# A change to a kernel

A Trainium2 kernel in raw Bass. Each change is traced through the code before it is run; then its result is given, and at the end why.

## The inputs

From the reference program:

~~~python
D_MODEL = 2048
BATCH = 1
SEQ = 256
DEPTH = 1
DEC_BATCH = 8
DEC_SEQ = 8
PAST_LEN = 256
PAGE_SIZE = 128
F32 = jnp.float32
N_META = 16
RMS_EPS = 1e-6
M_H = 4
M_DK = 128
M_DV = 256
M_CHUNK = 64
F_BIAS_INIT = 3.0
A_H = 8
A_DH = 128
IDX_H = 16
IDX_D = 64
TOPK_MAX = 256
Q_BLOCK = 128
REL_BUCKETS = 32
REL_MAX_DIST = 128
PEER_H = 8
PEER_DQ = 256
N_KEYS = 128
N_EXPERTS = N_KEYS * N_KEYS
PEER_TOPK = 16
PEER_BLOCK = 128
IN_SPLITS = (M_H * M_DK, M_H * M_DK, M_H * M_DV, M_H * M_DV, M_H, M_H,
             A_H * A_DH, A_H * A_DH, A_H * A_DH, IDX_H * IDX_D, IDX_D, IDX_H)
P_IN = sum(IN_SPLITS)
MIX = M_H * M_DV + A_H * A_DH
kernel_name = 'mlstm_dsa_peer_hybrid_step'
_drawn_inputs = setup_inputs
def setup_inputs(seed: int = 0) -> dict:
    key = jax.random.key(seed)
    ks = jax.random.split(key, 24)
    n_pages = PAST_LEN // PAGE_SIZE
    n_used = DEC_BATCH * n_pages
    n_pool = n_used + max(1, n_used // 4)
    def nrm(k, shape, s):
        return jax.random.normal(k, shape, F32) * s
    page_table = jax.random.permutation(ks[8], n_pool)[:n_used].reshape(DEC_BATCH, n_pages).astype(jnp.int32)
    return {
        'x_prompt': nrm(ks[0], (BATCH, SEQ, D_MODEL), 1.0),
        'x_sample': nrm(ks[1], (DEC_BATCH, DEC_SEQ, D_MODEL), 1.0),
        'cache_k': nrm(ks[2], (DEPTH, n_pool, PAGE_SIZE, A_H, A_DH), 1.0),
        'cache_v': nrm(ks[3], (DEPTH, n_pool, PAGE_SIZE, A_H, A_DH), 1.0),
        'cache_kidx': nrm(ks[4], (DEPTH, n_pool, PAGE_SIZE, IDX_D), 1.0),
        'state_C': nrm(ks[5], (DEPTH, DEC_BATCH, M_H, M_DK, M_DV), 0.1),
        'state_n': nrm(ks[6], (DEPTH, DEC_BATCH, M_H, M_DK), 0.1),
        'state_m': nrm(ks[7], (DEPTH, DEC_BATCH, M_H), 1.0),
        'page_table': page_table,
        'meta_tokens': nrm(ks[9], (N_META, D_MODEL), 1.0),
        'rel_bias': nrm(ks[10], (REL_BUCKETS, A_H), 0.5),
        'final_norm_g': 1.0 + nrm(ks[11], (D_MODEL,), 0.02),
        'norm1_g': 1.0 + nrm(ks[12], (DEPTH, D_MODEL), 0.02),
        'w_in': nrm(ks[13], (DEPTH, D_MODEL, P_IN), D_MODEL ** -0.5),
        'b_i': nrm(ks[14], (DEPTH, M_H), 0.1),
        'b_f': F_BIAS_INIT + nrm(ks[15], (DEPTH, M_H), 0.1),
        'mh_norm_g': 1.0 + nrm(ks[16], (DEPTH, M_H * M_DV), 0.02),
        'w_out': nrm(ks[17], (DEPTH, MIX, D_MODEL), MIX ** -0.5),
        'norm2_g': 1.0 + nrm(ks[18], (DEPTH, D_MODEL), 0.02),
        'peer_wq': nrm(ks[19], (DEPTH, D_MODEL, PEER_H * PEER_DQ), D_MODEL ** -0.5),
        'peer_k1': nrm(ks[20], (DEPTH, PEER_H, N_KEYS, PEER_DQ // 2), (PEER_DQ // 2) ** -0.5),
        'peer_k2': nrm(ks[21], (DEPTH, PEER_H, N_KEYS, PEER_DQ // 2), (PEER_DQ // 2) ** -0.5),
        'peer_u': nrm(ks[22], (DEPTH, N_EXPERTS, D_MODEL), D_MODEL ** -0.5),
        'peer_v': nrm(ks[23], (DEPTH, N_EXPERTS, D_MODEL), PEER_H ** -0.5),
    }
def setup_inputs(seed=0):
    import zlib
    import numpy as np
    out = dict(_drawn_inputs(seed))
    spreads = {}
    factors = {'final_norm_g': 8.423, 'b_f': 8.0, 'mh_norm_g': 3.107, 'norm2_g': 3.274}
    for name, (base, spread) in spreads.items():
        noise = np.random.default_rng([zlib.crc32(name.encode()), seed]).standard_normal(out[name].shape)
        drawn = base * np.exp(spread * noise) if base else spread * noise
        out[name] = __import__('jax').numpy.asarray(drawn.astype(out[name].dtype))
    for name, factor in factors.items():
        out[name] = (out[name] * factor).astype(out[name].dtype)
    return out
~~~

## The kernel

This version passes the check below. Parts that the changes do not touch are left out, as marked.

~~~python
from contextlib import ExitStack
import numpy as np
import concourse.bass as bass
from concourse import mybir
ALU = mybir.AluOpType
ACT = mybir.ActivationFunctionType
F32 = mybir.dt.float32
I32 = mybir.dt.int32
U32 = mybir.dt.uint32
FR = mybir.dt.float32r
AX_X = mybir.AxisListType.X
P = 128
D = 2048
KC = D // P
META, SEQ, SB, ST = 16, 256, 8, 8
TP = META + SEQ
TS = SB * ST
T = TP + TS
N = SEQ + TS
MH, DK, DV = 4, 128, 256
AH, DH = 8, 128
IH, ID = 16, 64
TOPK_P = 64
PAST, PAGE = 256, 128
TOPK_S = (PAST + ST) // 4
KS = PAST + ST
QW = AH * ST // 2
QG = AH // 2 * (QW + ST)
HS = TS // 2
NK = 128
PH, PK = 8, 16
BUCKETS = 32
EPS = 1e-6
NEG = -1.0e30
GONE = -3.0e38
C_MQ, C_MK, C_MV, C_MO = 0, 512, 1024, 2048
C_IG, C_FG = 3072, 3076
C_AQ, C_AK, C_AV, C_IQ, C_IK, C_IW = 3080, 4104, 5128, 6152, 7176, 7240
J_MQ, J_MK, J_MV, J_MO, J_AQ, J_AK, J_AV, J_IQ = 0, 4, 8, 16, 24, 32, 40, 48
NJ = 56
TILES = NJ + 2
SLOTS = [*range(J_IQ, J_IQ + 8)]
for pair in range(2):
    SLOTS += [J_MQ + 2 * pair, J_MQ + 2 * pair + 1, J_MK + 2 * pair, J_MK + 2 * pair + 1, *range(J_MV + 4 * pair, J_MV + 4 * pair + 4)]
SLOTS += [*range(J_MO, J_MO + 8), *range(J_AQ, J_IQ)]
HEAD_FIRST = 18
IX_FIRST = 34
NO_META = {*range(J_MQ, J_MQ + 4), *range(J_MO, J_MO + 8), *range(J_AQ, J_AQ + 8), *range(J_IQ, J_IQ + 8)}
NAT = [(0, 128), (128, 128), (256, 16), (TP, TS)]
XTILES = [(0, 128), (128, 128), (256, 80)]
# ... lines 51 to 56 stand in the diff
RING = KC - len(HELD)
SEEN = (META + P, TP)
SINCE = (0, 112, 240)
SCORE_AT = (0, 256, 400, 416)
SAMPLE_ORDER = (0, 4, 1, 5, 2, 6, 3, 7)
SAMPLE_BANK = {0: 0, 1: 0, 4: 1, 5: 1, 2: 2, 3: 2, 6: 3, 7: 3}
HD = 1024
HSTEPS = 6
POINTS_B = 2 * KC + 3 + 4 + 2 * KC + 1 + 8
LD = 256
SMALL_LOADS = 11
SM = 100
IROWS = MH + IH
def bucket_of(rel):
    rel = np.maximum(rel, 0)
    half = BUCKETS // 2
    nf = np.maximum(rel, 1).astype(np.float32)
    scale = np.float32(np.log(128 / half))
    large = half + (np.log(nf / np.float32(half)).astype(np.float32) / scale * np.float32(BUCKETS - half)).astype(np.int32)
    return np.where(rel < half, rel, np.minimum(large, BUCKETS - 1))
def head_row_at(h):
    return QW * (h // 2) + ST * (h % 2)
def constants():
    p = np.arange(P)
    out = {}
    out["ident"] = np.eye(P)
    out["ones"] = np.ones((P, P))
    out["iota"] = np.tile(np.arange(P), (P, 1))
    s = np.arange(TP)
    out["causal_p"] = np.stack([np.where(s[None] <= META + 128 * i + p[:, None], 0, NEG) for i in range(2)], 1).reshape(P, -1)
    t = META + np.arange(SEQ)
    out["decay_p"] = np.stack([np.where(c + p[:, None] <= t[None], 0, NEG) for c, _ in NAT[:3]], 1).reshape(P, -1)
    r = np.arange(TS)
    same = r[:, None] // ST == r[None] // ST
    out["decay_s"] = np.where(same & (r[:, None] <= r[None]), 0, NEG)
    ks = np.arange(KS)
    out["causal_s"] = np.where(ks[None] <= PAST + (r % ST)[:, None], 0, NEG)
    out["head_row"] = (np.arange(MH)[:, None, None] == np.arange(MH)[None, :, None]).repeat(P, 2).reshape(MH, -1)
    out["spread_h"] = np.arange(IROWS)[:, None] - MH == (p // ST)[None]
    out["same_t"] = (p % ST)[:, None] == np.tile(np.arange(ST), SB)[None]
    ht = np.arange(QW)
    out["pick_b"] = ((r // ST)[:, None, None] == np.arange(SB)[None, :, None]) & ((r % ST)[:, None, None] == (ht % ST)[None, None])
# ... lines 99 to 103 left out
    at, packed, col = {}, [], 0
    for name, a in out.items():
        at[name] = (col, a.shape)
# ... lines 107 to 109 left out
def plan_jobs():
# ... lines 111 to 113 left out
    early = [(key, n % 8) for n, key in enumerate(jobs)] + [(("gcols",), 4), (("bias", 0), 5), (("bias", 1), 6)] + [(("bt", h), 4 + h % 4) for h in range(AH)]
# ... lines 115 to 133 left out
    jobs = early + [(key, n % 8) for n, key in enumerate(jobs)]
# ... lines 135 to 150 left out
    order, home, turn, used = {}, {}, {}, [0] * 8
    for n, (key, b) in enumerate(jobs):
        order[key], home[key], turn[key] = n, b, used[b]
        used[b] += 1
    return order, home, turn
def build(nc, a, o, consts, const_at):
# ... lines 157 to 159 left out
    def at(name, offset, shape, dt=F32):
        return nc.alloc_sbuf_tensor_at(name, shape, dt, offset=base + offset, align_bytes=4)
    def sem(name):
        return ctx.enter_context(nc.semaphore(name))
    UV_DR = a["peer_uv"]
    ROUNDS = [PH * PK, PH * PK, PH * PK // 2]
    FIRST = [0, PH * PK, 2 * PH * PK]
    TOTAL = sum(ROUNDS)
    COLS = [P, P, TS]
    def tile_of(r):
        t = 0 if r < FIRST[1] else 1 if r < FIRST[2] else 2
        return t, r - FIRST[t]
    APART = tuple(range(3, PH * PK - 4, 4))
# ... lines 173 to 191 left out
    def tail_sync(sp, out):
# ... lines 193 to 213 left out
        def broadcast(dst, src, done):
            sp.dma_start(dst[:], bass.AP(tensor=src.tensor, offset=src.offset, ap=[[0, P], [1, D]])).then_inc(S[done], 16)
        sp.wait_ge(S["qpad_done"], SB)
        full_rows(a["w_out"][0], 0, range(1))
        sp.wait_ge(S["knew_done"], SB)
        full_rows(a["w_out"][0], 0, range(1, 3))
        take(sp, ("sL", SB - 1))
        full_rows(a["w_out"][0], 0, range(3, 6))
        xp, xs = a["x_prompt"][0], a["x_sample"].rearrange("b t d -> (b t) d")
        yp, ys = o["y_prompt"][0], o["y_sample"].rearrange("b t d -> (b t) d")
        take(sp, ("sP", SB - 1))
        full_rows(a["w_out"][0], 0, range(6, KC // 2))
        evacuated(sp, ("sT2",))
        sp.dma_start(h1[0][:], xp[0:P]).then_inc(S["xr_in"], 16)
        full_rows(a["w_out"][0], 0, range(KC // 2, KC))
        broadcast(g2, a["norm2_g"][0], "g2_in")
        full_rows(a["peer_wq"][0], 1, range(KC // 2))
        sp.dma_start(kT12[:], a["keys"].rearrange("d (n k) -> d n k", n=2 * PH)).then_inc(S["keys_in"], 16)
        full_rows(a["peer_wq"][0], 1, range(KC // 2, KC))
        take(sp, ("wq", 0, 3))
        sp.dma_start(h1[1][:], xp[P:2 * P]).then_inc(S["xr_in"], 16)
        for n in range(2):
            sp.dma_start(h1[2][TS * n:TS * n + TS, :], xs).then_inc(S["xr_in"], 16)
        weight_rows(a["w_out"][0], 2)
        weight_rows(a["peer_wq"][0], 3)
        broadcast(gf, a["final_norm_g"], "gf_in")
        for t in range(2):
            sp.wait_ge(S["y_done"], t + 1)
            out(yp[P * t:P * t + P], h1[t][:])
        for d in range(4):
            part = slice(512 * d, 512 * d + 512)
            sp.wait_ge(S["y_done"], 3 + d)
            out(ys[:, part], h1[2][0:TS, part])
    def tail_tensor(pe, open_bank, close, flip):
        def add_rows(r):
            t, j = tile_of(r)
            w = COLS[t]
            if r in APART:
                return
            if j == 0:
                if t == 0:
                    banks_idle(pe, ("pS", 0, 3), range(4, 8))
                elif t == 1:
                    banks_idle(pe, ("pS", 2, 3), range(4))
                elif t == 2:
                    pe.wait_ge(S["y_done"], 1)
            if t and j == 0:
# ... lines 261 to 267 stand in the diff
                for d in range(4):
                    pe.matmul(accs[t][d][0:w, :], ident[:, 0:w], h1[t][:, 512 * d:512 * d + 512], start=False, stop=False, skip_group_check=True)
            for d in range(4):
                mm = pe.matmul(accs[t][d][0:w, :], diag[(sums_by(r) - 1) % ND][:, 0:w], rows_in[r % NG][:, D + 512 * d:D + 512 * d + 512],
                               start=(r == 0), stop=last, skip_group_check=True)
            mm.then_inc(S["acc_done"], 1)
        def sample_turn():
            b = open_bank(("sT2",))
            evacuated(pe, ("sO",))
            for c in range(AH // 2):
                mm = flip(b[:, c * P:(c + 1) * P], outS[:, c * DH:(c + 1) * DH], P)
            close(mm)
        def query(t, q, what):
            b = open_bank((what, t, q))
            evacuated(pe, (("wq" if what == "qt" else "qt"), t, q))
            for n in range(4):
                part = slice((4 * q + n) * P, (4 * q + n + 1) * P)
                if what == "qt":
                    mm = flip(b[:, n * P:(n + 1) * P], qqn[t][:, part], P)
                else:
                    mm = pe.matmul(b[:, n * P:(n + 1) * P], x2T[t][:, 4 * q + n, :], kT12[:, 4 * q + n, :], start=True, stop=True)
            close(mm)
        def first_query(k):
            if k == KC - 4:
                query(0, 0, "qt")
            elif k == KC - 3:
                pe.wait_ge(S["keys_in"], 16)
                query(0, 0, "pS")
            elif k == KC - 2:
                query(0, 1, "qt")
        def product(part, lhs, beside):
            key = ("wo", "wq")[part % 2]
            if part < 2:
                outs = [open_bank((key, 0, d)) for d in range(4)]
                if part == 0:
                    pe.wait_ge(S["lhs_lo"], 1)
                def cell(k, d):
                    n = KC * part + k
                    pe.wait_ge(S["wk_lo"], n + 1)
                    cols = slice(512 * d, 512 * d + 512)
                    pe.matmul(outs[d][:], lh[:, k, :], wfh[n % NH][:, cols], start=(k == 0), stop=False)
                    pe.matmul(outs[d][:], ll[:, k, :], wfh[n % NH][:, cols], start=False, stop=False)
                    mm = pe.matmul(outs[d][:], lh[:, k, :], wfl[n % NF][:, cols], start=False, stop=(k == KC - 1))
# ... lines 311 to 389 left out
        while done[0] < TOTAL:
# ... lines 391 to 400 left out
    def tail_scalar(act, link):
        def exp_gate(t, h):
            act.wait_ge(S["best_done"], PH * t + h + 1)
# ... lines 404 to 414 left out
        def one_gelu(r):
            t, j = tile_of(r)
# ... lines 417 to 420 left out
            if t < 2:
                act.wait_ge(S["gate_done"], PH * t + j // PK + 1)
# ... lines 423 to 440 left out
        def project(g, beside):
            tiles = ((0,), (1, 2))[g]
            def squares_of(t, d):
                evacuated(act, ("wo", t, d))
                part = slice(512 * d, 512 * d + 512)
# ... lines 446 to 482 left out
            if g == 0:
                for n in range(KC + 2, 2 * KC):
                    weight_high(act, n)
                for q, what in ((0, "wq"), (1, "wq"), (0, "qt"), (0, "pS"), (1, "qt"), (2, "wq"), (3, "wq"),
                                (1, "pS"), (2, "qt"), (3, "qt"), (2, "pS"), (3, "pS")):
                    if what == "wq":
                        evacuate((what, 0, q), qqn[0][:, 512 * q:512 * q + 512])
                    else:
                        evacuate((what, 0, q), (x2T if what == "qt" else sc)[0][:, 4 * q:4 * q + 4, :])
                return
            else:
                for f in range(2):
                    for _ in range(KC):
                        beside()
                    if f == 0:
                        act.wait_ge(S["e_done"], PH)
                    for t in tiles:
                        for d in range(2 * f, 2 * f + 2):
                            evacuate(("wq", t, d), qqn[t][:, 512 * d:512 * d + 512])
            beside()
            for t in tiles:
                for q, what in ((0, "qt"), (1, "qt"), (0, "pS"), (2, "qt"), (1, "pS"), (3, "qt"), (2, "pS"), (3, "pS")):
                    evacuate((what, t, q), (x2T if what == "qt" else sc)[t][:, 4 * q:4 * q + 4, :])
                    if what == "pS":
                        beside()
        project(0, lambda: None)
        exp_gate(0, 0)
        point, done = [0], [0]
        gate_at = {HSTEPS * h - 1: (0, h) for h in range(1, PH)}
        for t in (1, 2):
            gate_at.update({POINTS_B + HSTEPS * (PH * (t - 1) + h) + 5: (t, h) for h in range(PH)})
        def beside():
            point[0] += 1
            while done[0] < min(rounds_by(point[0]), TOTAL):
                one_gelu(done[0])
                done[0] += 1
            if point[0] in gate_at:
                exp_gate(*gate_at[point[0]])
        project(1, beside)
        while done[0] < TOTAL:
            beside()
        nc.scalar.activation(nst[0][:, 6:7], ident[:, 0:1], ACT.Sqrt)
        row_squares(2)
        row_root(2)
    def tail_pool(pool):
        take(pool, ("wq", 0, 3))
        for t in range(3):
            if t == 2:
                pool.wait_ge(S["c_rows"], 1)
            ids = expert2 if t == 2 else expert[t]
            for j in range(ROUNDS[t]):
                r = FIRST[t] + j
                if t < 2 and j % PK == 0:
                    pool.wait_ge(S["e_done"], PH * t + j // PK + 1)
# ... lines 537 to 543 stand in the diff
        def top_pair(tops, places, src):
            link(nc.vector.max(tops[:, 0:8], src))
            link(nc.vector.max_index(places[:, 0:8], tops[:, 0:8], src))
        def next_pair(tops, places, src):
            link(nc.vector.match_replace(src, tops[:, 0:8], src, GONE))
            link(nc.vector.max(tops[:, 8:16], src))
            link(nc.vector.max_index(places[:, 8:16], tops[:, 8:16], src))
        def key_of(n):
            link(nc.vector.tensor_tensor(equal[:], rows3(placef[:, n, :]), cols3(iota[:, 0:PK]), ALU.is_equal))
            link(nc.vector.tensor_tensor(equal[:], equal[:], cols3(bestf[:, n, :]), ALU.mult))
            link(nc.vector.tensor_reduce(slot[:, n, :], equal[:], AX_X, ALU.add))
        def head_step(t, h, u):
            if u < 2:
                if h % 2 == 0 and u == 0:
                    evacuated(dve, ("pS", t, h // 2))
                top_pair(best[:, u, :], besti[:, u, :], sc[t][:, 2 * h + u, :])
                next_pair(best[:, u, :], besti[:, u, :], sc[t][:, 2 * h + u, :])
            elif u == 2:
                link(nc.vector.tensor_tensor(cand[:].rearrange("p (k j) -> p k j", k=PK), rows3(best[:, 0, :]), cols3(best[:, 1, :]), ALU.add))
                link(nc.vector.tensor_copy(bestf[:], besti[:]))
                top_pair(sums, pair, cand[:])
            elif u == 3:
                next_pair(sums, pair, cand[:])
                nc.vector.tensor_tensor(gate[t][:, h, :], sums[:], sums[:, 0:1].to_broadcast([P, PK]), ALU.subtract).then_inc(S["best_done"], 1)
                link(nc.vector.tensor_scalar(place[:, 0, :], pair[:], 4, None, ALU.logical_shift_right))
                link(nc.vector.tensor_scalar(place[:, 1, :], pair[:], 15, None, ALU.bitwise_and))
                link(nc.vector.tensor_copy(placef[:], place[:]))
            elif u == 4:
# ... lines 572 to 578 stand in the diff
        def halves():
            dve.wait_ge(S["e_done"], PH * 3)
            dve.wait_ge(S["gate_done"], PH * 3)
            flat = gate[2][:].rearrange("p h k -> p (h k)")
# ... lines 583 to 589 stand in the diff
            dve.wait_ge(S["sums_sq"], t + 1)
            link(nc.vector.tensor_reduce(yst[0:w, 0:1], ssq[0:w, 0:4], AX_X, ALU.add))
            nc.vector.tensor_scalar(ssq[0:w, 0:1], yst[0:w, 0:1], 1.0 / D, EPS, ALU.mult, ALU.add).then_inc(S["sums_ms"], 1)
        def row_out(t):
            w = COLS[t]
            dve.wait_ge(S["sums_rms"], t + 1)
            link(nc.vector.reciprocal(yst[0:w, 1:2], ssq[0:w, 0:1]))
            dve.wait_ge(S["gf_in"], 16)
            for d in range(4):
                part = slice(512 * d, 512 * d + 512)
                ins = nc.vector.scalar_tensor_tensor(h1[t][0:w, part], accs[t][d][0:w, :], yst[0:w, 1:2], gf[0:w, part], ALU.mult, ALU.mult)
                if t == 2 or d == 3:
# ... lines 602 to 608 stand in the diff
            n = APART.index(r)
            dve.wait_ge(S["weight_done"], r + 1)
            if n:
                dve.wait_ge(S["apart_done"], n)
            nc.vector.scalar_tensor_tensor(h1[0][:], rows_in[r % NG][:, D:2 * D], dots[0][:, r:r + 1], h1[0][:], ALU.mult, ALU.add).then_inc(S["apart_done"], 1)
        def row_work(r):
            t, j = tile_of(r)
            if t and j == 1:
                row_mean(t - 1)
            if t and j == 2:
                row_out(t - 1)
        def project(g, beside):
            tiles = ((0,), (1, 2))[g]
            def add_input(t, d):
                part = slice(512 * d, 512 * d + 512)
                b = take(dve, ("wo", t, d))
                give(nc.vector.tensor_tensor(h1[t][:, part], h1[t][:, part], b[:], ALU.add), ("wo", t, d))
            if g == 0:
                for n in range(2, KC):
                    weight_low(dve, n)
                    if n == 5:
                        samples_twice()
            dve.wait_ge(S["xr_in"], 64 if g else 16)
            if g == 0:
                for d in range(2):
                    add_input(0, d)
                weight_low(dve, KC)
                for d in range(2, 4):
                    add_input(0, d)
            else:
                for f in range(2):
                    for _ in range(KC):
                        beside()
                    for t in tiles:
                        for d in range(2):
                            add_input(t, 2 * f + d)
            beside()
            dve.wait_ge(S["norm_sq"], g + 1)
            for t in tiles:
                link(nc.vector.tensor_reduce(nst[t][:, 5:6], nst[t][:, 0:4], AX_X, ALU.add))
                ins = nc.vector.tensor_scalar(nst[t][:, 4:5], nst[t][:, 5:6], 1.0 / D, EPS, ALU.mult, ALU.add)
            ins.then_inc(S["norm_ms"], 1)
# ... lines 651 to 653 left out
            for t in tiles:
                link(nc.vector.reciprocal(nst[t][:, 5:6], nst[t][:, 4:5]))
                for q in range(4):
                    part = slice(512 * q, 512 * q + 512)
                    nc.vector.scalar_tensor_tensor(x2n[t][:, part], h1[t][:, part], nst[t][:, 5:6], g2[:, part], ALU.mult, ALU.mult).then_inc(S["x2n_done"], 1)
# ... lines 659 to 670 left out
        def samples_twice():
            evacuated(dve, ("sT2",))
            link(nc.vector.tensor_tensor(ident2[:], ident[:, 0:TS], ident[:, TS:P], ALU.add))
# ... lines 674 to 681 left out
        left = [(0, h, u) for h in range(1, PH) for u in range(HSTEPS)]
        def beside():
            point[0] += 1
            last = min(rounds_by(point[0]), TOTAL)
# ... lines 686 to 699 left out
        for t in (1, 2):
            left += [(t, h, u) for h in range(PH) for u in range(HSTEPS)]
# ... lines 702 to 705 left out
        while done[0] < TOTAL:
# ... lines 707 to 709 left out
    with ctx:
# ... lines 711 to 715 left out
        small = 7232
# ... lines 717 to 719 left out
        xnat = at("xnat", PR, [P, 3, D])
# ... lines 721 to 727 left out
        g1 = at("g1", 8192, [P, D])
        squares = at("squares", 16384, [P, D])
# ... lines 730 to 767 left out
        bi = at("bi", small, [MH, 1])
        bf = at("bf", small + 4, [MH, 1])
        m0 = at("m0", small + 8, [MH, SB])
        pages = at("pages", small + 40, [1, SB * 2], I32)
        nrow = at("nrow", small + 104, [SB * MH, P])
        relb = at("relb", small + 616, [BUCKETS, AH])
        npr = at("npr", small + 648, [P, MH])
        nsa = at("nsa", small + 664, [P, SB * MH])
# ... lines 776 to 802 left out
        kT = [at(f"kT{s}", o_, [P, AH, KS]) for s, o_ in enumerate((NR, 113408, PR + 14528))]
        pz = at("pz", 96768, [P, 2, AH, 2 * HS - ST])
        vpage = [at(f"vpage{s}", o_, [P, 2, AH * DH]) for s, o_ in enumerate((PR + 6336, NR + 8448, PR + 22976, PR + 14528))]
# ... lines 806 to 810 left out
        scoreS = at("scoreS", 134752, [TS, KS])
        keepS = at("keepS", TS0 + 2304, [TS, KS])
        biasS = at("biasS", 133696, [P, KS])
        top8S = at("top8S", TS0 + 3360, [P, 8])
        logitS = [at(f"logitS{s}", AV + 2304 + s * 1056, [P, KS]) for s in range(2)]
        stS = at("stS", AV + 4416, [P, 4])
        outS = at("outS", 8192, [P, AH * DH // 2])
        h1 = [at(f"h1_{n}", 8192 + 8192 * n, [P, D]) for n in range(3)]
        rows_in = [at(f"rows_in{n}", 32768 + 16384 * n, [P, 2 * D]) for n in range(NG)]
        diag = [at(f"diag{n}", 98304 + 512 * n, [P, P]) for n in range(ND)]
        wk = [at(f"wk{n}", 100352 + 4096 * n, [P, HD]) for n in range(NW)]
        full_at = (88064, 62464, 70656, 100352, 108544, 116736, 78848)
        wf = [at(f"wf{n}", o_, [P, D]) for n, o_ in enumerate(full_at)]
        wfl = [at(f"wfl{n}", o_, [P, D], FR) for n, o_ in enumerate(full_at)]
        wfh = [at(f"wfh{n}", o_, [P, D], FR) for n, o_ in enumerate((29696, 54272, 46080, 37888))]
        held = [at(f"held{n}", o_, [P, D]) for n, o_ in enumerate((WR + 33024, 162560))]
        lh = at("lh", 16640, [P, KC, P], FR)
        ll = at("ll", 176384, [P, KC, P], FR)
        TK = 124928
        sums = at("sums", TK, [P, PK])
        pair = at("pair", TK + 64, [P, PK], U32)
        best = at("best", TK + 128, [P, 2, PK])
        besti = at("besti", TK + 256, [P, 2, PK], U32)
        bestf = at("bestf", TK + 384, [P, 2, PK])
        place = at("place", TK + 512, [P, 2, PK], U32)
        placef = at("placef", TK + 640, [P, 2, PK])
        slot = at("slot", TK + 768, [P, 2, PK])
        cand = at("cand", TK + 896, [P, PK * PK])
        equal = at("equal", TK + 1920, [P, PK, PK])
        gsum = [at(f"gsum{n}", TK + 2944 + 32 * n, [P, PH]) for n in range(3)]
        ssq = at("ssq", TK + 3040, [P, 4])
        yst = at("yst", TK + 3056, [P, 4])
        nst = [at(f"nst{n}", TK + 3072 + 32 * n, [P, 8]) for n in range(3)]
        ident2 = at("ident2", TK + 3168, [P, TS])
        gf = at("gf", WR + 33024, [P, D])
        mix2 = at("mix2", 128512, [P, KC, P])
        x2n = [at(f"x2n{n}", 154368 + 8192 * n, [P, D]) for n in range(3)]
        x2T = [at(f"x2T{n}", o_, [P, KC, P]) for n, o_ in enumerate((178944, WR + 33024 + 8192, 128512))]
        qqn = [at(f"qqn{n}", o_, [P, D]) for n, o_ in enumerate((187136, 178944, 187136))]
        sc = [at(f"sc{n}", o_, [P, 2 * PH, NK]) for n, o_ in enumerate((187136, 178944, 187136))]
        kT12 = at("kT12", 195328, [P, 2 * PH, NK])
        g2 = at("g2", 203520, [P, D])
# ... lines 853 to 858 stand in the diff
        accs = [bank[4:8], bank[0:4], bank[4:8]]
        rb_dram = nc.dram_tensor("rb_dram", (AH, RW), F32).ap()
        bank_free = [sem(f"bank_free{i}") for i in range(8)]
        mm_ready = sem("mm_ready")
        S = {n: sem(n) for n in (
            "const_in", "ki_sent", "v_sent", "m_sent", "small_in", "x_in0", "x_in1", "x_in2", "g1_in", "mean_done", "rms_done",
            "gate_rows", "bhot_in", "bt_in", "act_step", "vec_step", "square", "square_used",
            "rnorm_sqrt", "rnorm_done", "xn_done", "xnh_done", "xnl_done", "w_hi", "w_lo", "w_in0", "w_in1",
            "proj_mm", "proj_lo", "proj_hi", "gates", "gates_ln", "rows_done", "rows_exp",
            "decay_done", "decay_raw", "exp_step", "den", "var", "mk_copied", "mix_done", "ssq", "rms", "cout_sent", "c_in", "c_sent",
            "head_zero", "kwz_done", "natk_sent0", "natk_sent1", "out_sent", "row_sent", "relu_used", "logit_done",
            "exp_done", "prob_done", "iqz_zero", "iqz_done", "ki_in", "iqz_half", "sO_done", "pz_zero", "knew_done", "wz_done", "keepS_done",
            "qpad_zero", "qpad_done", "k_in0", "k_in1", "k_in2", "v_in0", "v_in1", "v_in2", "v_in_last", "logitS_done", "expS_done", "probS_done",
            "best_done", "gate_exp", "e_done", "wk_used", "wk_hi", "wk_lo", "lhs_hi", "lhs_lo", "xr_in", "g2_in", "keys_in", "norm_sq", "norm_ms", "norm_rms",
            "x2n_done", "mix_dup", "c_rows",
            "dot_done", "gelu_done", "gate_done", "weight_done", "diag_done", "acc_done", "apart_done", "sums_sq", "sums_ms", "sums_rms", "y_done", "gf_in",
        )}
        row_in = [sem(f"row_in{n}") for n in range(NG)]
        wk_in = [sem(f"wk_in{n}") for n in range(NW)]
        wf_in = [sem(f"wf_in{n}") for n in range(NF)]
        def take(eng, key):
            eng.wait_ge(mm_ready, JOB[key] + 1)
            return bank[HOME[key]]
        def give(ins, key):
            return ins.then_inc(bank_free[HOME[key]], 1)
        def evacuated(eng, key):
            eng.wait_ge(bank_free[HOME[key]], TURN[key] + 1)
        def banks_idle(eng, key, which=range(8)):
            for b in which:
                n = sum(1 for k in JOB if HOME[k] == b and JOB[k] <= JOB[key])
                if n > 0:
                    eng.wait_ge(bank_free[b], n)
        def tile_width(n):
            return SM if n == 1 else P
        def tile_tokens(n):
            return META if n >= 2 and SLOTS[n - 2] in NO_META else 0
        def evacuated_by(n):
            return ("proj_lo", 2 * (n // 4) + n % 4) if n % 4 < 2 else ("proj_hi", 2 * (n // 4) + n % 4 - 1)
        scale_k = float(DK) ** -0.5
        scale_a = float(DH) ** -0.5
        scale_i = float(ID) ** -0.5 * float(IH) ** -0.5
        block = ctx.enter_context(nc.Block())
        outs_sent = [0]
        @block.sync
        def _(sp):
# ... lines 904 to 921 left out
            sp.dma_start(g1[:], bass.AP(tensor=g.tensor, offset=g.offset, ap=[[0, P], [1, D]])).then_inc(S["g1_in"], 16)
# ... lines 923 to 946 left out
            src = bass.AP(tensor=rb_dram.tensor, offset=rb_dram.offset, ap=[[1, P], [RW, AH], [1, BTW]])
            sp.dma_start(bt_raw[:], src).then_inc(S["bt_in"], 16)
            for h in range(AH):
                src = bass.AP(tensor=rb_dram.tensor, offset=rb_dram.offset + RW * h + 8, ap=[[1, ST], [1, KS]])
# ... lines 951 to 994 left out
            for i, (_, w_) in enumerate(NAT):
                sp.dma_start(rows_out("kidx", i), nki[0:w_, i, :]).then_inc(S["ki_sent"], 16)
            for i, (_, w_) in enumerate(NAT):
# ... lines 998 to 1035 left out
        def _(pe):
# ... lines 1037 to 1065 left out
            def head_rows(h):
# ... lines 1067 to 1078 left out
                for f in range(2):
                    b = open_bank(("nV", h, f))
                    for j, (c, w) in enumerate(NAT):
                        mm = flip(b[0:w, j * P:(j + 1) * P], projT[:, J_MV + 2 * h + f, c:c + w], P)
                    close(mm)
            def head_sums(h):
                b = open_bank(("nK", h))
                for j, (c, w) in enumerate(NAT):
# ... lines 1087 to 1109 left out
            def head_states(h):
                pe.wait_ge(S["kwz_done"], h + 1)
                for n, q in enumerate(SAMPLE_ORDER):
                    g = SAMPLE_BANK[q]
                    rows_ = slice(TS // 2 * (q // 4), TS // 2 * (q // 4) + TS // 2)
# ... lines 1115 to 1138 left out
            for i, (_, w) in enumerate(XTILES):
# ... lines 1140 to 1148 left out
            for n in range(1, TILES):
# ... lines 1150 to 1153 left out
                if n == HEAD_FIRST - 2:
# ... lines 1155 to 1157 left out
                    for j, (c, w) in enumerate(NAT):
                        mm = flip(b[0:w, MH * j:MH * j + MH], crow[:, c:c + w], MH)
                    for j, (c, w) in enumerate(NTILES):
# ... lines 1161 to 1187 left out
            for i, (c, w) in enumerate(NAT):
                mm = flip(b[0:w, ID * i:ID * i + ID], ikT[0:ID, c:c + w], ID)
            close(mm)
            for i, (c, w) in enumerate(NAT):
# ... lines 1192 to 1241 left out
            def head_tokens(h, half):
                col = DH * (AH // 4 * half + h // 4)
# ... lines 1244 to 1263 left out
            for q in range(SB + 2):
# ... lines 1265 to 1268 left out
                if q >= 2:
# ... lines 1270 to 1275 left out
                    half, since = n // (SB // 2), HS - ST - ST * (n % (SB // 2))
                    for four in range(AH // 4):
                        for g in range(2):
                            for h in range(4 * four, 4 * four + 4):
                                mm = pe.matmul(head_tokens(h, half), pz[:, g, h, since:since + HS], values_at(n)[:, g, h * DH:(h + 1) * DH],
# ... lines 1281 to 1292 left out
            for half in range(2):
                for h in range(AH):
                    mm = pe.matmul(head_tokens(h, half), pzn[:, h, HS * half:HS * half + HS], av_nat[0:TS, 3, h * DH:(h + 1) * DH],
# ... lines 1296 to 1299 left out
        def _(act):
            steps = [0]
            def link(ins):
                steps[0] += 1
                ins.then_inc(S["act_step"], 1)
                act.wait_ge(S["act_step"], steps[0])
# ... lines 1306 to 1323 left out
            def tile_out(n):
                act.wait_ge(S["proj_mm"], n)
                t0 = tile_tokens(n)
                if n == 1:
                    for half in range(2):
                        nc.scalar.copy(ikT[ID * half:ID * half + ID, :], bank[1][0:ID, 0:T])
# ... lines 1330 to 1407 left out
            for i, (_, w) in enumerate(NAT):
                ins = nc.scalar.copy(nki[0:w, i, :], b[0:w, ID * i:ID * i + ID])
            give(ins, ("natki",))
            for i, (_, w) in enumerate(NAT):
# ... lines 1412 to 1460 left out
        def _(pool):
# ... lines 1462 to 1470 left out
            for h in range(MH):
# ... lines 1472 to 1475 left out
                nc.gpsimd.tensor_tensor(kwz[:], keys_, ends, ALU.mult).then_inc(S["kwz_done"], 1)
# ... lines 1477 to 1480 left out
            for n in range(2):
                rows_ = slice(ID * n, ID * n + ID)
# ... lines 1483 to 1506 left out
        def _(dve):
            steps = [0]
            def link(ins):
                steps[0] += 1
                ins.then_inc(S["vec_step"], 1)
                dve.wait_ge(S["vec_step"], steps[0])
            def row_scale(i):
# ... lines 1514 to 1516 left out
                nc.vector.tensor_scalar(r, r, 1.0 / D, EPS, ALU.mult, ALU.add).then_inc(S["mean_done"], 1)
# ... lines 1518 to 1520 left out
                nc.vector.scalar_tensor_tensor(xnat[0:w, i, :], xnat[0:w, i, :], s, g1[0:w, :], ALU.mult, ALU.mult).then_inc(S["xn_done"], 1)
# ... lines 1522 to 1528 left out
            def low(n):
                w = tile_width(n)
                dve.wait_ge(S["w_hi"], n)
                part = slice(P * (n % 2), P * (n % 2) + w)
# ... lines 1533 to 1538 left out
            def gate_inputs():
                b = bank[1]
                dve.wait_ge(S["proj_lo"], 1)
                nc.vector.tensor_scalar(li[:], b[ID:ID + MH, 0:T], bi[:, 0:1], None, ALU.add)
                nc.vector.tensor_scalar(mrow[:], b[96:96 + MH, 0:T], bf[:, 0:1], None, ALU.add).then_inc(S["gate_rows"], 1)
                dve.wait_ge(S["gate_rows"], 1)
                link(nc.vector.tensor_scalar(tmp[:], mrow[:], -1.0, None, ALU.mult))
                nc.vector.tensor_tensor(tmp[:], tmp[:], mrow[:], ALU.max).then_inc(S["gates"], 1)
            def scans(spans):
                for c, w, start in spans:
                    nc.vector.tensor_tensor_scan(bcum[:, c:c + w], lf[:, c:c + w], tmp[:, c:c + w], 0.0, ALU.add, ALU.add)
                    ins = nc.vector.tensor_tensor_scan(mrow[:, c:c + w], lf[:, c:c + w], li[:, c:c + w], start, ALU.add, ALU.max)
                link(ins)
            def gate_rows():
                link(nc.vector.tensor_tensor(rrow[:], bcum[:], mrow[:], ALU.subtract))
                nc.vector.tensor_tensor(crow[:], li[:], bcum[:], ALU.subtract)
                nc.vector.tensor_tensor(wrow[:, TP:T].rearrange("h (b t) -> h b t", t=ST), rrow[:, TP:T].rearrange("h (b t) -> h b t", t=ST),
                                        m0[:].rearrange("h (b a) -> h b a", a=1).to_broadcast([MH, SB, ST]), ALU.add).then_inc(S["rows_done"], 1)
            def index_sum(i, h):
# ... lines 1558 to 1560 left out
                if h == 0:
                    ins = nc.vector.tensor_scalar(keep[i][:, 0:w], relu[k % 3][:, 0:w], wcol[:, i, 0:1], None, ALU.mult)
                else:
                    ins = nc.vector.scalar_tensor_tensor(keep[i][:, 0:w], relu[k % 3][:, 0:w], wcol[:, i, h:h + 1], keep[i][:, 0:w], ALU.mult, ALU.add)
                ins.then_inc(S["relu_used"], 1)
                dve.wait_ge(S["relu_used"], k + 1)
            def best_eight(i, n):
                causal = const("causal_p")[:, i * TP:i * TP + SEEN[i]]
                scores = keep[i][:, 0:SEEN[i]]
                if n == 0:
                    link(nc.vector.tensor_tensor(scores, scores, causal, ALU.add))
                link(nc.vector.max(top8[:], scores))
                link(nc.vector.match_replace(scores, top8[:], scores, GONE))
                if n == TOPK_P // 8 - 1:
                    link(nc.vector.tensor_scalar(scores, scores, -2.0e38, NEG, ALU.is_gt, ALU.mult))
                    link(nc.vector.tensor_tensor(scores, scores, causal, ALU.add))
            mask = const("decay_p")
            def head_decay(h):
                b = take(dve, ("mR", h))
                for j in range(3):
                    w = NAT[j][1]
                    since = SINCE[j]
                    ins = nc.vector.scalar_tensor_tensor(gated[0:w, j, since:SEQ], b[0:w, since:SEQ], ccol[0:w, j, h:h + 1],
                                                         mask[0:w, j * SEQ + since:(j + 1) * SEQ], ALU.add, ALU.add)
                ins.then_inc(S["decay_raw"], 1)
                nc.vector.scalar_tensor_tensor(decayS[:], b[0:TS, SEQ:N], ccol[0:TS, 3, h:h + 1], const("decay_s"), ALU.add, ALU.add).then_inc(S["decay_raw"], 1)
                nc.vector.tensor_copy(abc[:], b[:, N:N + TS].rearrange("p (b t) -> p b t", t=ST)[:, :, ST - 1])
                give(nc.vector.tensor_tensor(qz[:, :, 0:ST], projT[:, J_MQ + h, TP:T].rearrange("p (b t) -> p b t", t=ST),
                                             b[:, N:N + TS].rearrange("p (b t) -> p b t", t=ST), ALU.mult), ("mR", h))
# ... lines 1590 to 1592 left out
                for j in range(3):
                    w = NAT[j][1]
                    part = gated[0:w, j, SINCE[j]:SEQ]
                    nc.vector.scalar_tensor_tensor(part, b[0:w, SCORE_AT[j]:SCORE_AT[j] + SEQ - SINCE[j]], scale_k, part, ALU.mult, ALU.mult)
                dve.wait_ge(S["decay_done"], 2 * h + 2)
                give(nc.vector.scalar_tensor_tensor(gatedS[:], b[0:TS, SCORE_AT[3]:SCORE_AT[3] + TS], scale_k, decayS[:], ALU.mult, ALU.mult), ("mS", h))
            def head_norm(h):
# ... lines 1600 to 1602 left out
                link(nc.vector.scalar_tensor_tensor(hst[:, 6:9], hst[:, 0:3], EPS, hst[:, 0:3], ALU.mult, ALU.mult))
                dve.wait_ge(S["ssq"], 3 * (h + 1))
                nc.vector.scalar_tensor_tensor(hst[:, 3:6], hst[:, 3:6], 1.0 / DV, hst[:, 6:9], ALU.mult, ALU.add).then_inc(S["var"], 1)
                dve.wait_ge(S["rms"], h + 1)
                link(nc.vector.reciprocal(hst[:, 9:12], hst[:, 3:6]))
                for i in range(2):
                    give(nc.vector.tensor_scalar(hnorm[i][:], b[i][:, 0:DV], hst[:, 9 + i:10 + i], None, ALU.mult), ("mN", h, i))
                give(nc.vector.tensor_scalar(hnormS[:], b[2][0:TS, 0:DV], hst[0:TS, 11:12], None, ALU.mult), ("sN", h))
            def head_states(h):
                for g, pair in enumerate(((0, 1), (4, 5), (2, 3), (6, 7))):
                    b = take(dve, ("sC", h, g))
                    for q in pair:
                        ins = nc.vector.scalar_tensor_tensor(C0[:, q, 0:DV], C0[:, q, 0:DV], abc[:, q:q + 1], b[:, DV * (q % 2):DV * (q % 2) + DV], ALU.mult, ALU.add)
                    give(ins, ("sC", h, g))
            def head_turns(h):
# ... lines 1618 to 1627 left out
                link(nc.vector.tensor_tensor(state_n, n0[:, :, h], abc[:], ALU.mult))
                give(nc.vector.tensor_tensor(state_n, state_n, b[:, 2 * TS:2 * TS + SB], ALU.add), ("sT", h))
# ... lines 1630 to 1635 left out
            for n in range(1, TILES + 2):
# ... lines 1637 to 1661 left out
                elif 48 <= n < 56:
# ... lines 1663 to 1665 left out
                    link(nc.vector.tensor_scalar(slot_, slot_, gcol[:, n:n + 1], None, ALU.mult))
                elif n == HEAD_FIRST - 1:
# ... lines 1668 to 1670 left out
                    for j, (_, w) in enumerate(NAT):
                        nc.vector.tensor_copy(ccol[0:w, j, :], b[0:w, MH * j:MH * j + MH])
                    for j, (_, w) in enumerate(NTILES):
# ... lines 1674 to 1693 left out
            for c, w in NTILES:
                nc.vector.tensor_tensor(mix[c // P][:, 0:AH, :], projT[:, J_MV:J_MV + AH, META + c:META + c + w],
                                        projT[:, J_MO:J_MO + AH, META + c:META + c + w], ALU.mult).then_inc(S["mix_done"], 1)
            for i, (_, w) in enumerate(NAT):
# ... lines 1698 to 1708 left out
            for i in range(2):
                if i:
                    dve.wait_ge(S["iqz_zero"], 1)
                    b = take(dve, ("wrep",))
                    give(nc.vector.tensor_tensor(n_block(wz), b[:, 0:TS].rearrange("p (b t) -> p b t", t=ST),
                                                 const("same_t").rearrange("p (b t) -> p b t", t=ST), ALU.mult), ("wrep",))
                    evacuated(dve, ("wrep",))
                    dve.sem_inc(S["wz_done"], 1)
                for h in range(AH + 1):
                    if h < AH:
# ... lines 1719 to 1723 left out
                        give(nc.vector.scalar_tensor_tensor(logit[k % 3][:, 0:w], b[:, 0:w], scale_a, bt[:, h, P - P * i:P - P * i + w], ALU.mult, ALU.add), ("aL", i, h))
                        evacuated(dve, ("aL", i, h))
                        nc.vector.tensor_tensor_reduce(logit[k % 3][:, 0:w], logit[k % 3][:, 0:w], keep[i][:, 0:w], -1.0, -GONE, ALU.add, ALU.min,
                                                       st[:, k % 2:k % 2 + 1]).then_inc(S["logit_done"], 1)
                    if h:
# ... lines 1729 to 1731 left out
                        nc.vector.tensor_scalar(logit[k % 3][:, 0:SEEN[i]], logit[k % 3][:, 0:SEEN[i]], st[:, 4 + k % 2:5 + k % 2], None, ALU.mult).then_inc(S["prob_done"], 1)
            b = take(dve, ("sScore",))
            give(nc.vector.tensor_tensor(scoreS[:], b[0:TS, 0:KS], const("causal_s"), ALU.add), ("sScore",))
# ... lines 1735 to 1742 left out
            link(nc.vector.tensor_scalar(keepS[:], scoreS[:], -2.0e38, NEG, ALU.is_gt, ALU.mult))
            nc.vector.tensor_tensor(keepS[:], keepS[:], const("causal_s"), ALU.add).then_inc(S["keepS_done"], 1)
            dve.wait_ge(S["iqz_done"], 1)
            link(nc.vector.tensor_reduce(same8[:], ident[0:TS, 0:TS].rearrange("p (b t) -> p b t", t=ST), AX_X, ALU.add))
            for q in range(SB + 1):
# ... lines 1748 to 1750 left out
                if q < SB:
# ... lines 1752 to 1754 left out
                    give(nc.vector.scalar_tensor_tensor(logitS[q % 2][:], b[:, 0:KS], scale_a, biasS[:], ALU.mult, ALU.add), ("sL", q))
                    evacuated(dve, ("sL", q))
                    nc.vector.tensor_reduce(stS[:, q % 2:q % 2 + 1], logitS[q % 2][:], AX_X, ALU.max, negate=True).then_inc(S["logitS_done"], 1)
                if q:
# ... lines 1759 to 1761 left out
                    nc.vector.tensor_scalar(newS[:, ST * n:ST * n + ST], logitS[n % 2][:, PAST:KS], top8S[:, n % 2:n % 2 + 1], None, ALU.mult)
                    nc.vector.tensor_scalar(logitS[n % 2][:, 0:PAST], logitS[n % 2][:, 0:PAST], top8S[:, n % 2:n % 2 + 1], None, ALU.mult).then_inc(S["probS_done"], 1)
            b = take(dve, ("sQ",))
            for h in range(AH):
                ins = nc.vector.tensor_tensor(pzn[:, h, :].rearrange("p (n t) -> p n t", t=ST),
                                              b[0:TS, head_row_at(h):head_row_at(h) + ST].rearrange("p (a t) -> p a t", a=1).to_broadcast([TS, SB, ST]),
                                              same8[:].rearrange("p (n a) -> p n a", a=1).to_broadcast([TS, SB, ST]), ALU.mult)
# ... lines 1769 to 1775 left out
OUTS = [("y_prompt", (1, SEQ, D)), ("y_sample", (SB, ST, D)),
# ... lines 1777 to 1780 left out
def kernel(**inputs):
# ... lines 1782 to 1794 left out
    small = np.zeros((D, SM), w.dtype)
    small[:, 0:ID] = w[:, C_IK:C_IK + ID]
    small[:, ID:ID + MH] = w[:, C_IG:C_IG + MH]
    small[:, ID + MH:ID + MH + IH] = w[:, C_IW:C_IW + IH]
    small[:, 96:96 + MH] = w[:, C_FG:C_FG + MH]
    arrays["in_w_small"] = small
    a["w_small"] = nc.dram_tensor("in_w_small", small.shape, F32, kind="ExternalInput").ap()
    arrays["in_peer_uv"] = np.concatenate([arrays.pop("in_peer_u")[0], arrays.pop("in_peer_v")[0]], 1)
    a["peer_uv"] = nc.dram_tensor("in_peer_uv", arrays["in_peer_uv"].shape, F32, kind="ExternalInput").ap()
# ... lines 1804 to 1809 left out
    arrays["in_keys"] = np.ascontiguousarray(keys.transpose(3, 0, 1, 2).reshape(P, 2 * PH * NK))
# ... lines 1811 to 1817 left out
~~~

## The check

Each version is built for the chip and then run in the instruction-level simulator with its race detector on. The run must end, and the outputs must be finite and agree with the reference within bounds. A version can fail by a data race, a semaphore race, a deadlock, NaN or inf, wrong values, a read of memory that it has not written, or a refusal by the build. The simulator fills memory that was never written with NaN and refuses most reads of bytes that still belong to an earlier tile.

## Change 1, to the kernel above

~~~diff
--- before.py
+++ after.py
@@ -51,6 +51,7 @@
 NTILES = [(0, 128), (128, 128), (256, 64)]
 BTW = 400
 RW = 528
+HALF = NK * NK // 2
 NG, ND, NW, NF, NH = 4, 4, 6, 7, 4
 NQ = 3
 HELD = (KC - 2, KC - 1)
@@ -261,7 +262,7 @@
                 for d in range(4):
                     pe.matmul(accs[t][d][0:w, :], ident[:, 0:w], h1[t][:, 512 * d:512 * d + 512], start=True, stop=False, skip_group_check=True)
             pe.wait_ge(S["diag_done"], sums_by(r))
-            pe.wait_ge(row_in[r % NG], 16 * (r // NG + 1))
+            pe.wait_ge(row_in[r % NG], 32 * (r // NG + 1))
             last = j == ROUNDS[t] - 1
             if t == 0 and last:
                 pe.wait_ge(S["apart_done"], len(APART))
@@ -537,7 +538,12 @@
                 if r >= NG:
                     row_used(pool, r - NG)
                 nc.gpsimd.indirect_dma_start(out=rows_in[r % NG][:], out_offset=None, in_=UV_DR,
-                                             in_offset=bass.IndirectOffsetOnAxis(ap=ids[:, j:j + 1], axis=0)).then_inc(row_in[r % NG], 16)
+                                             in_offset=bass.IndirectOffsetOnAxis(ap=ids[:, j:j + 1], axis=0),
+                                             bounds_check=HALF - 1, oob_is_err=False).then_inc(row_in[r % NG], 16)
+                far = farther2 if t == 2 else farther[t]
+                nc.gpsimd.indirect_dma_start(out=rows_in[r % NG][:], out_offset=None, in_=UV_DR,
+                                             in_offset=bass.IndirectOffsetOnAxis(ap=far[:, j:j + 1], axis=0), element_offset=HALF * 2 * D,
+                                             bounds_check=HALF - 1, oob_is_err=False).then_inc(row_in[r % NG], 16)
     def tail_vector(dve, link):
         rows3 = lambda v: v.rearrange("p (k a) -> p k a", a=1).to_broadcast([P, PK, PK])
         cols3 = lambda v: v.rearrange("p (a k) -> p a k", a=1).to_broadcast([P, PK, PK])
@@ -572,7 +578,9 @@
                 key_of(0)
             else:
                 key_of(1)
-                nc.vector.scalar_tensor_tensor(expert[t][:, PK * h:PK * h + PK], slot[:, 0, :], float(NK), slot[:, 1, :], ALU.mult, ALU.add).then_inc(S["e_done"], 1)
+                ids = slice(PK * h, PK * h + PK)
+                link(nc.vector.scalar_tensor_tensor(expert[t][:, ids], slot[:, 0, :], float(NK), slot[:, 1, :], ALU.mult, ALU.add))
+                nc.vector.tensor_scalar(farther[t][:, ids].bitcast(U32), expert[t][:, ids].bitcast(U32), HALF, None, ALU.bitwise_xor).then_inc(S["e_done"], 1)
                 dve.wait_ge(S["gate_exp"], PH * t + h + 1)
                 link(nc.vector.reciprocal(gsum[t][:, h:h + 1], gsum[t][:, h:h + 1]))
                 nc.vector.tensor_scalar(gate[t][:, h, :], gate[t][:, h, :], gsum[t][:, h:h + 1], None, ALU.mult).then_inc(S["gate_done"], 1)
@@ -583,7 +591,8 @@
             for n in range(2):
                 half = slice(TS * n, TS * n + TS)
                 link(nc.vector.tensor_copy(gate2[half, :], flat[half, half]))
-                ins = nc.vector.tensor_copy(expert2[half, :], expert[2][half, half])
+                nc.vector.tensor_copy(expert2[half, :], expert[2][half, half])
+                ins = nc.vector.tensor_copy(farther2[half, :], farther[2][half, half])
             ins.then_inc(S["c_rows"], 1)
         def row_mean(t):
             w = COLS[t]
@@ -602,7 +611,7 @@
                     ins.then_inc(S["y_done"], 1)
         def one_dot(r):
             t, j = tile_of(r)
-            dve.wait_ge(row_in[r % NG], 16 * (r // NG + 1))
+            dve.wait_ge(row_in[r % NG], 32 * (r // NG + 1))
             u = rows_in[r % NG][:, 0:D]
             nc.vector.tensor_tensor_reduce(u, u, x2n[t][:], 1.0, 0.0, ALU.mult, ALU.add, dots[t % 2][:, j:j + 1]).then_inc(S["dot_done"], 1)
         def apart(r):
@@ -853,6 +862,8 @@
         expert = [at(f"expert{n}", 2048 + 512 * n, [P, PH * PK], I32) for n in range(3)]
         gate = [at(f"gate{n}", 3584 + 512 * n, [P, PH, PK]) for n in range(3)]
         dots = [at(f"dots{n}", 5120 + 512 * n, [P, PH * PK]) for n in range(2)]
+        farther = [at(f"farther{n}", o_, [P, PH * PK], I32) for n, o_ in enumerate((6144, 6656, 1536))]
+        farther2 = at("farther2", small + 512, [P, PH * PK // 2], I32)
         expert2 = at("expert2", small, [P, PH * PK // 2], I32)
         gate2 = at("gate2", small + 256, [P, PH * PK // 2])
         bank = [ctx.enter_context(nc.psum_tensor(f"bank{i}", [P, 512], F32)) for i in range(8)]
~~~

### Trace

1. The diff, hunk by hunk.
 - Constants: `HALF = NK * NK // 2` = 8192.
 - `add_rows` (PE): the wait on `row_in[r % NG]` goes from `16 * (r // NG + 1)` to `32 * (r // NG + 1)`.
 - `tail_pool`: the one gather per round gets `bounds_check=HALF - 1, oob_is_err=False`. A second gather into the same `rows_in[r % NG][:]` follows, indexed by `far`, with `element_offset=HALF * 2 * D` and its own +16.
 - `head_step`: `expert` is written under `link`. A new xor writes `farther[t]` and carries `e_done`.
 - `halves`: a copy fills `farther2`, and `c_rows` moves to it.
 - `one_dot` (DVE): the same change, 16 to 32.
 - Buffers: three `farther` tiles and `farther2`.

2. Index arithmetic. For expert 5, the first gather takes row 5. The xor gives 5 + 8192 = 8197, above the bound 8191, so the second gather skips that partition. For expert 8192, the first gather skips it. The xor gives 0, and the offset 8192 * 4096 elements reaches row 8192. For expert 16383, the xor gives 8191, which the bound admits, and the row reached is 16383, the last of the table. Each partition is therefore named by exactly one of the two gathers, and the full 2 * D row is written. Neither a stale row nor an access past the table arises, provided a skipped index leaves its destination alone, as `oob_is_err=False` requests.

3. Is the xor legal and exact? Input and output are both `bitcast(U32)`, with the integer immediate `HALF`. The Trainium skill's page on DVE scalar operands says that bit-vector mode passes raw bits and that XOR is exact on the 32-bit lane. `expert[t]` is I32, so its bits are the integer. The form resembles `ALU.bitwise_and` with 15 on `pair`. The preceding write is under `link`, so the xor waits for its completion. `e_done` still rises once per head, now after both tiles, and Pool's `PH * t + j // PK + 1` covers them. The count agrees.

4. Does `halves` signal too early? The order is expert2 copy, farther2 copy, with only the last farther2 copy carrying `c_rows`. DVE is strict FIFO, and the n = 0 copy of `expert2` in the passing version likewise relied on a later increment. Pool waits `c_rows` >= 1 before reading either tile at t = 2. The source `farther[2]` is complete because `dve.wait_ge(S["e_done"], PH * 3)` stands first. This closes.

5. Addresses. `farther` 0 and 1 occupy 6144..6656 and 6656..7168; `dots` ends at 5120 + 1024 = 6144 and `small` is 7232. `farther[2]` is 1536..2048, below `expert[0]` at 2048 and above three 512-byte constants (ident, ones, iota), if these are packed in order. `farther2` runs from 7744 to 8000; `gate2` ends at 7232 + 512 = 7744, and `h1[0]` starts at 8192. None of the printed tail tiles overlaps.

6. Older tenants. `farther2` covers `small + 512` to `small + 768`: the end of `nrow` (to 616), `relb` (616 to 648), `npr` (648 to 664) and most of `nsa` (664 to 792). `expert2` and `gate2` stopped at 512, so `relb`, `npr` and `nsa` are overlaid by it for the first time among the tiles printed. Whether some output DMA still reads `npr` or `nsa` is in left-out lines. `halves` runs after all three tiles' heads, very late, but an order must come from a wait; the printed lines do not settle it. The bytes 6144..7168 are likewise partly used by earlier phases, and DVE itself writes `farther` only past `evacuated(dve, ("pS", ...))`.

7. Semaphore counts. Round 0 on slot 0 gives 16 + 16 = 32; both consumers wait for 32. Round 4 makes 64, waited as `32 * 2`. Round 319 uses slot 3, and 319 // 4 + 1 = 80, so 2560. The next pair into a slot is issued only after `row_used(pool, r - NG)`. Two DMAs share one semaphore, but only the full total of both meets the wait, so no partial mixture can satisfy it. The rounds of `APART` read `rows_in` after `weight_done`, which follows from the dot and its wait. This closes.

8. The pair of gathers itself. Both have `out=rows_in[r % NG][:]`, [128, 4096], and the second is issued directly after the first:
 `... .then_inc(row_in[r % NG], 16)`
 `far = farther2 if t == 2 else farther[t]`
 `nc.gpsimd.indirect_dma_start(out=rows_in[r % NG][:], ...`
 No `pool.wait_ge(row_in[...], 32 * (r // NG) + 16)` stands between them. Does sharing the Pool queue order them? The Trainium skill's DMA page says that two DMAs through the same engine are not ordered in their writes, that nothing orders them across the 16 engines, and that only a completion semaphore does. So round 0 already has two unordered writers declared over the same 64 bytes-per-16 region of slot 0, that is bytes 32768 to 49152 on all partitions.

9. Correction to step 8's wording: the shared region is 16384 bytes per partition, 32768 to 49152. Do the actual bytes collide? By step 2 the partitions are disjoint at run time, so the values come out right in either order. That disjointness exists only in the index data. The operands name the whole tile twice, so a detector that goes by operands sees overlapping writes with no order; one that follows the rows actually written sees none. Which kind is used is not printed.

10. Weighing. The arithmetic, counts, consumers and printed placements hold, and wrong values or a hang find no support. The remaining exposures are the two unordered gathers into one `rows_in` slot, met at round 0 on every schedule, and behind it the new overlay of `npr` and `nsa`, whose ordering is unseen. Both point to a data race. The forecast is a data race on `rows_in`, with a pass as the alternative if the race detector judges skipped rows as untouched.

Verdict before the run: it fails with a data race (chance of passing: 42 in 100).

### Result

The version failed with a data race.

~~~text
RaceCondition: Single-core race (core 0)
WRITE(rows_in0_163) without proper synchronization with prior op WRITE(rows_in0_163) that updates row_in0 to 16, but this WRITE only waited on row_in0 >= 0. Both are SDMA packets (numbered per (queue, engine) ring, over the whole run, in the order their producers registered them): prior is packets on SWDGE queue 0 (qPoolDynamic) engines 0,1,2,3,4,5,6,7,8,9,10,11,12,13,14,15 (#0 on engine 0); current is packets on SWDGE queue 0 (qPoolDynamic) engines 0,1,2,3,4,5,6,7,8,9,10,11,12,13,14,15 (#1 on engine 0): same ring (engine 0), but no packet from #0 up to (not including) #1 carries DMB or WB, an [cut]
Prior Instruction I-11289 :  PL DMACopy out=[dt.float32@rows_in0_163_set:[[4096, 128], [1, 4096]]] in=[dt.float32@in_peer_uv_set:[[4096, 16384], [1, 4096]], dt.int32@expert0_234_set:[[128, 128], [1, 1]], R[Pool_val_8191_11287]] queue=qPoolDynamic mode=Copy oob_is_err=False cce_op=AluOpType.bypass single_packet=False ant_dge_precooked=False  update:S[row_in0]+=16
Current Instruction I-11292 :  PL DMACopy out=[dt.float32@rows_in0_163_set:[[4096, 128], [1, 4096]]] in=[dt.float32@in_peer_uv_set:[[4096, 16384], [1, 4096]], dt.int32@farther0_242_set:[[128, 128], [1, 1]], R[Pool_val_8191_11290]] queue=qPoolDynamic mode=Copy oob_is_err=False cce_op=AluOpType.bypass single_packet=False ant_dge_precooked=False  update:S[row_in0]+=16
~~~

## Trying a fix

Step 8 found it: I-11289 takes `row_in0` to 16, and I-11292 writes `rows_in0_163` again after waiting only for 0. The cut text denies a barrier. Pool must wait for `32 * (r // NG) + 16` between the gathers, which also covers every later round.

~~~diff
--- before.py
+++ after.py
@@ -542,4 +542,5 @@
                                              bounds_check=HALF - 1, oob_is_err=False).then_inc(row_in[r % NG], 16)
                 far = farther2 if t == 2 else farther[t]
+                pool.wait_ge(row_in[r % NG], 32 * (r // NG) + 16)
                 nc.gpsimd.indirect_dma_start(out=rows_in[r % NG][:], out_offset=None, in_=UV_DR,
                                              in_offset=bass.IndirectOffsetOnAxis(ap=far[:, j:j + 1], axis=0), element_offset=HALF * 2 * D,
~~~

Each slot's semaphore stands at `32 * (r // NG)` before its pair, so the new wait is met only by the whole first gather. The second then brings it to the 32-multiple that DVE and PE await. The first gather needs nothing behind the wait, so no deadlock arises. The remaining risk is the storage of `farther` and `farther2`, whose earlier tenants, `npr` and `nsa` among them, have some uses in left-out lines. A pass is likely. Chance of passing: 77 in 100.

The patched version passed the check.

The run confirms that the wait between the gathers removes the reported race and that every count is met; the patched version was not run on a chip. It runs the `npr` and `nsa` overlay and the other hunks together with the rest of the change, and tests none of them alone. The patch keeps the change whole, but Pool now stands at each first gather and cannot issue later ones meanwhile. If skipped indices leave their partitions alone, the two gathers write the same values with or without the wait, so the patch only quiets the check.

## Why change 1 failed

The Trainium skill's DMA page gives the rule: one queue does not order two DMAs' writes, and the completion semaphore does. Before the change each round had a single gather, so no second gather wrote a slot within a round. If a skipped index leaves its partition untouched, on which the patched version also relies, order cannot alter the values on a chip (not run), so only the checker objects.

The trace in hindsight. Step 8 decided it. Its "64 bytes-per-16 region" is false, as step 9 corrected. Step 5's last sentence is too wide: the new tiles overlap no printed tail tile, but `lh` at 16640 overlaps `h1[1]`, which runs from 16384 to 24576, in the kernel before the change too.

The open question in step 9 is settled: for the destination, here the `rows_in` tile, the detector counts the declared operand, not the partitions that the indices select. Step 6 rested on left-out lines about `npr` and `nsa`; the patched version keeps `farther2` at `small + 512` and passes, so the simulator finds no fault there. Step 7's reuse order rested on `row_used`, whose body is left out. Step 2 assumed that skipped indices leave the destination alone; the same gathers pass when ordered.

To carry over. When one gather is split into two bounds-checked gathers into the same tile, check for a completion wait between them: indices that never select the same partition do not order the two writes for this detector, and neither does sharing Pool's queue.
